# A change to a kernel

A Trainium2 kernel in Tile. Each change is traced through the code before it is run; then its result is given, and at the end why.

## The inputs

From the reference program:

~~~python
D_MODEL = 1024
BATCH = 1
SEQ = 1024
DEPTH = 2
BLOCK_Q = 128
EPS = 1e-6
NEG_INF = -1e30
ROPE_THETA = 10000.0
MLA_HEADS = 8
MLA_Q_RANK = 256
MLA_KV_RANK = 128
MLA_NOPE = 64
MLA_ROPE = 32
MLA_QK = MLA_NOPE + MLA_ROPE
MLA_V = 64
SB_HEADS = 8
SB_DIM = 64
SB_WIDTH = SB_HEADS * SB_DIM
FOX_HEADS = 16
FOX_DIM = 64
FOX_WIDTH = FOX_HEADS * FOX_DIM
D_FF = ((8 * D_MODEL // 3 + 255) // 256) * 256
EVEN_IN = MLA_Q_RANK + MLA_KV_RANK + MLA_ROPE + 3 * SB_WIDTH
EVEN_OUT = MLA_HEADS * MLA_V + SB_WIDTH
ODD_IN = 3 * FOX_WIDTH + FOX_HEADS
ODD_OUT = FOX_WIDTH
kernel_name = 'hybrid_mla_stickbreaking_fox_block'
_drawn_inputs = setup_inputs
def setup_inputs(seed: int = 0) -> dict:
    key = jax.random.key(seed)
    ks = iter(jax.random.split(key, 32))
    def dense(shape):
        return jax.random.normal(next(ks), shape, jnp.float32) * shape[0] ** -0.5
    def gain(n):
        return 1.0 + 0.1 * jax.random.normal(next(ks), (n,), jnp.float32)
    x = jax.random.normal(next(ks), (BATCH, SEQ, D_MODEL), jnp.float32)
    offsets = jax.random.randint(next(ks), (BATCH, 1), 0, SEQ, dtype=jnp.int32)
    positions = (offsets + jnp.arange(SEQ, dtype=jnp.int32)[None, :]).astype(jnp.int32)
    return {
        'x': x,
        'positions': positions,
        'l0_attn_norm': gain(D_MODEL),
        'l0_w_in': dense((D_MODEL, EVEN_IN)),
        'l0_mla_q_a_norm': gain(MLA_Q_RANK),
        'l0_mla_w_q_up': dense((MLA_Q_RANK, MLA_HEADS * MLA_QK)),
        'l0_mla_kv_a_norm': gain(MLA_KV_RANK),
        'l0_mla_w_kv_up': dense((MLA_KV_RANK, MLA_HEADS * (MLA_NOPE + MLA_V))),
        'l0_mla_q_norm': gain(MLA_QK),
        'l0_mla_k_norm': gain(MLA_QK),
        'l0_w_o': dense((EVEN_OUT, D_MODEL)),
        'l0_ffn_norm': gain(D_MODEL),
        'l0_w_gate': dense((D_MODEL, D_FF)),
        'l0_w_up': dense((D_MODEL, D_FF)),
        'l0_w_down': dense((D_FF, D_MODEL)),
        'l1_attn_norm': gain(D_MODEL),
        'l1_w_in': dense((D_MODEL, ODD_IN)),
        'l1_fox_f_bias': 3.0 + 0.5 * jax.random.normal(next(ks), (FOX_HEADS,), jnp.float32),
        'l1_fox_q_norm': gain(FOX_DIM),
        'l1_fox_k_norm': gain(FOX_DIM),
        'l1_w_o': dense((ODD_OUT, D_MODEL)),
        'l1_ffn_norm': gain(D_MODEL),
        'l1_w_gate': dense((D_MODEL, D_FF)),
        'l1_w_up': dense((D_MODEL, D_FF)),
        'l1_w_down': dense((D_FF, D_MODEL)),
    }
def setup_inputs(seed=0):
    import zlib
    import numpy as np
    out = dict(_drawn_inputs(seed))
    spreads = {}
    factors = {'l0_mla_q_a_norm': 5.447,
     'l0_mla_kv_a_norm': 3.097,
     'l0_mla_q_norm': 4.685,
     'l0_mla_k_norm': 4.721,
     'l1_attn_norm': 2.751,
     'l1_fox_q_norm': 5.196,
     'l1_fox_k_norm': 5.103}
    for name, (base, spread) in spreads.items():
        noise = np.random.default_rng([zlib.crc32(name.encode()), seed]).standard_normal(out[name].shape)
        drawn = base * np.exp(spread * noise) if base else spread * noise
        out[name] = __import__('jax').numpy.asarray(drawn.astype(out[name].dtype))
    for name, factor in factors.items():
        out[name] = (out[name] * factor).astype(out[name].dtype)
    return out
~~~

## The kernel

This version passes the check below. Parts that the changes do not touch are left out, as marked.

~~~python
import math
from contextlib import ExitStack
import numpy as np
import concourse.bass as bass
import concourse.tile as tile
from concourse import mybir
F32 = mybir.dt.float32
F32R = mybir.dt.float32r
BF16 = mybir.dt.bfloat16
I32 = mybir.dt.int32
AF = mybir.ActivationFunctionType
ALU = mybir.AluOpType
AX = mybir.AxisListType
PSUM = bass.MemoryType.PSUM
DRAM = bass.MemoryType.DRAM
P = 128
T = 1024
H = 512
EPS = 1e-6
NEG = -1e30
NB = T // P
VW = 65
DOWN = (3, 3, 3, 2)
ORDER = (1, 6, 5, 7, 2, 4, 3)
MU = (62, 2, 2)
BUFS = {"b4": 28, "TA": 3, "TB": 3, "C": 6, "hA": 2, "hB": 2, "r1": 1, "U2": 1, "U3": 1, "rs0": 1, "rs1": 1, "raw": 6, "S": 3, "wo": 5,
        "M": 2, "m8": 2, "mr": 2, "rd": 2, "rr": 2}
BANKS = {"pa": 2, "pb": 2, "pc": 2, "pd": 2}
AR = {"Sm": ("pa", "pb", "pc"), "sm": ("pa", "pb", "pc"), "St": ("pa", "pb", "pc")}
LAG = 12
RLAG = 7
MOFF = 56
PRE = 2
AMD = {(6, 0), (7, 0)}
FGT = 7
LATE = (0,)
PESQ = (0, 16)
EB4 = 3
SQT = "C"
VPRE = 6
GA = {0: (0, 2), 8: (0, 2), 16: (0, 1, 2, 3), 24: (0, 2)}
ROT = {"f": 2, "m": 2}
HK0 = (63, 70, 80)
HK1 = (127, 134, 144)
RINGS = {"T": ("TA", "TB"), "mt": ("S", "TB"), "hl": ("hA", "hB"), "hm": ("hA",), "s": ("hB", "b4"), "m": ("hA", "b4", "hB", "b4"), "f": ("hA", "b4", "hB", "b4"),
         "Ex": ("TA", "TB", "b4"), "Ey": ("TA", "TB", "raw"), "Ez": ("TA", "raw", "TB", "S"), "Eb": ("TA", "b4", "TB", "b4"),
         "ba": ("pa",), "bb": ("pb",), "bc": ("pc",), "pm": ("pd",), "mu": ("pc",), "Ss": ("pa", "pb"),
         **AR}
MAGIC = 12582912.0
PI_A, PI_B, PI_C = 6.28125, 1.9350051879882812e-3, 3.0199159819567529e-7
CST = {}
# ... lines 52 to 56 left out
CSTW = _off
CSTP = CST["ceil"][1]
class Steps:
    def __init__(self, gen, n, each):
        self.gen, self.due, self.each = gen, {}, each
        self.steps = range(0, n)
    def run(self, t):
        if t == self.steps[-1]:
            for _ in self.gen:
                pass
        elif t % self.each == 0:
            next(self.gen, None)
class Heads:
    def __init__(self, k, ph, n, lag, first, second, load, vsrc, oS, hooks={}, keep=False):
        self.hooks, self.keep = hooks, keep
        self.k, self.ph, self.n, self.lag, self.first, self.second, self.load = k, ph, n, lag, first, second, load
        self.vsrc, self.oS = vsrc, oS
        self.st, self.fix, self.due, self.ob = {}, {}, {}, {}
        self.steps = range(-3, n * NB + lag + 8 + 2 * RLAG)
    def later(self, k, f, *args):
        self.due.setdefault(self.step + k, []).append((f, args))
    def run(self, t):
        self.step = t
        k, n, st = self.k, self.n, self.st
        h, b = divmod(t + 3, NB)
        if h < n and b == 0:
            st[h] = {"h": h, "s": self}
            self.load(self, st[h], 0)
        if h < n and b == 6:
            self.load(self, st[h], 1)
        g, c = divmod(t - self.lag + VPRE, NB)
        if 0 <= g < n and c == 0 and g % 2 == 0:
            self.v = k.loadv(self.vsrc, g // 2)
        g, c = divmod(t - self.lag, NB)
        if 0 <= g < n and c == 0:
            if g % 2 == 0:
                self.o = [k.tl(x, "o") for x in (("rs0", "rs1") if g // 2 % 2 else ("U2", "U3"))]
            st[g].update(v=self.v, vi=g % 2, o=self.o, oS=self.oS[g // 2])
            st.pop(g - 2, None)
        h, b = divmod(t, NB)
        if 0 <= h < n:
            self.first(st[h], (b + ROT.get(self.ph, 0)) % NB, b)
        if 0 <= g < n:
            self.second(st[g], c)
        for f, args in self.due.pop(t, ()):
            f(*args)
        if t in self.hooks:
            self.hooks[t]()
def drive(*streams):
    at = min(s.steps[0] + o for s, o in streams)
    end = max(s.steps[-1] + o for s, o in streams)
    for t in range(at, end + 1):
        for s, o in streams:
            if t - o in s.steps:
                s.run(t - o)
    assert not any(s.due for s, _ in streams)
class Trunk:
    def __init__(self, tc, I, out):
        self.tc, self.nc, self.I, self.out = tc, tc.nc, I, out
        self.turn = {}
        self.rings = dict(RINGS)
    def tl(self, tag, name, shape=(P, H), dt=F32):
        if tag in self.rings:
            tag = self.ring(tag)
        return self.big.tile(list(shape), dt, name=name, tag=tag, bufs=BUFS[tag])
    def ring(self, name):
        tags = self.rings[name]
        self.turn[name] = n = self.turn.get(name, -1) + 1
        self.last = tags[n % len(tags)]
        return self.last
    def hl(self, name, shape=(P, 2, H), dt=F32R, ring="hl"):
        return self.tl(ring, name, shape, dt)
    def bank(self, name, shape=(P, H), ring="St"):
        return self.ps.tile(list(shape), F32, name=name, tag=self.ring(ring), bufs=BANKS[self.last])
    def split(self, hi, lo, src, sign=1.0):
        nc = self.nc
        if sign == 1.0:
            nc.scalar.activation(hi, src, AF.Copy)
            nc.vector.tensor_tensor(lo, src, hi.bitcast(F32), ALU.subtract)
        else:
            nc.scalar.activation(hi, src, AF.Copy, scale=sign)
            nc.vector.scalar_tensor_tensor(lo, src, sign, hi.bitcast(F32), ALU.mult, ALU.subtract)
    def add(self, o, a, b, pool=False):
        (self.nc.gpsimd if pool else self.nc.vector).tensor_tensor(o, a, b, ALU.add)
    def gadd(self, o, a, b, op):
        return self.nc.gpsimd.tensor_tensor(o, a, b, op)
    def load(self, dst, src):
        return self.nc.sync.dma_start(dst, src)
    def constants(self, es):
        tc, nc, I = self.tc, self.nc, self.I
        cp = self.cp
        c = cp.tile([P, CSTP], F32, name="cst")
        self.load(c, I["cst"][:, 0:CSTP])
        m = self.hl("cstm", (P, CSTW - CSTP), F32)
        self.load(m, I["cst"][:, CSTP:CSTW])
        self.c = lambda n: c[:, CST[n][0]:CST[n][1]]
        def cm(n):
            return m[:, CST[n][0] - CSTP:CST[n][1] - CSTP]
        self.ident = self.c("ident")
        self.identb = cp.tile([P, P], BF16, name="identb")
        nc.vector.tensor_copy(self.identb, self.ident)
        self.ceil = self.c("ceil")
        self.zi = cp.tile([P, H], F32, name="zi")
        nc.vector.memset(self.zi, 0.0)
        nc.vector.tensor_copy(self.zi[:, H - P:H], self.ident)
        self.maskk = cp.tile([P, 2 * P], BF16, name="maskkb")
        nc.vector.tensor_copy(self.maskk, cm("maskk"))
        self.maskq = cp.tile([P, P], BF16, name="maskqb")
        nc.vector.tensor_scalar(self.maskq, self.ceil, 0.0, None, ALU.min)
        self.blk = cp.tile([P, 2, 32], F32R, name="blkr")
        nc.vector.tensor_copy(self.blk, cm("blk").rearrange("p (a b) -> p a b", a=2))
        self.rblk = cp.tile([P, 32], F32R, name="rblkr")
        nc.vector.tensor_copy(self.rblk, cm("rblk"))
        self.kblk = cp.tile([P, 32], F32R, name="kblkr")
        nc.vector.tensor_copy(self.kblk, cm("kblk"))
        self.oner = cp.tile([P, P], F32R, name="oner")
        nc.vector.tensor_scalar(self.oner, self.ident, 0.0, 1.0, ALU.mult, ALU.add)
        self.one = self.oner.bitcast(F32)
        self.eps = cp.tile([P, 1], F32, name="eps")
        nc.vector.memset(self.eps, EPS)
        g = cp.tile([P, I["gains"].shape[1]], F32, name="gains")
        self.load(g, I["gains"])
        self.g = g
        self.gq = cp.tile([P, 3], F32, name="gq")
        nc.vector.tensor_scalar(self.gq[:, 0:2], g[:, 35:37], 96 ** -0.5, None, ALU.mult)
        nc.vector.tensor_scalar(self.gq[:, 2:3], g[:, 39:40], 0.125, None, ALU.mult)
        self.gn = cp.tile([P, 2], F32, name="gn")
        nc.vector.tensor_scalar(self.gn[:, 0:1], self.gq[:, 2:3], -1.0, None, ALU.mult)
        nc.vector.tensor_scalar(self.gn[:, 1:2], g[:, 40:41], -1.0, None, ALU.mult)
        self.half = cp.tile([P, P], F32R, name="halfr")
        nc.vector.tensor_copy(self.half, cm("half"))
        self.dr = es.enter_context(tc.tile_pool(name="dram", bufs=1, space=DRAM))
    def rstd(self, out, ps, n, tag="T"):
        nc = self.nc
        rows = ps.shape[0]
        y = self.tl(tag, "y", ps.shape)
        out = y if out is None else out
        t = self.tl(tag, "t", ps.shape)
        nc.scalar.activation(y, ps, AF.Abs_reciprocal_sqrt, bias=self.eps[0:rows], scale=1.0 / n)
        nc.vector.scalar_tensor_tensor(t, y, -0.5 / n, y, ALU.mult, ALU.mult)
        nc.vector.scalar_tensor_tensor(t, ps, n * EPS, t, ALU.add, ALU.mult)
        nc.vector.scalar_tensor_tensor(out, t, 1.5, y, ALU.add, ALU.mult)
        return out
    def xadds(self, xa, xb):
        X11, X12, X21, X22 = xa[0], xa[1], xb[0], xb[1]
        T1 = self.tl("T", "T1")
        self.gadd(T1, X12, X11, ALU.subtract)
        T2 = self.tl("T", "T2")
        self.gadd(T2, X22, T1, ALU.subtract)
        T3 = X12
        self.gadd(T3, X22, X12, ALU.subtract)
        T4 = self.tl("T", "T4")
        self.gadd(T4, T2, X21, ALU.subtract)
        return (1, X11), (6, T2), (5, T1), (7, T3), (2, X21), (4, T4), (3, X22)
    def xprep(self, X, i, xa, xb):
        self.xsplit(X, i, self.xadds(xa, xb))
    def xsplit(self, X, i, parts):
        for n, s in parts:
            t = self.tl("b4", "xo", (P, 2, H), F32R)
            X[n, i] = t
            self.split(t[:, 0], t[:, 1], s)
    def pair(self, w, nk, X, evac, first=None, acc=None):
        nc = self.nc
        raw = []
        for b in range(4):
            t = self.tl("raw", "raw", (P, 4, P))[:, 0:nk]
            self.load(t, w[:, b])
            raw.append(t)
        A11, A12, A21, A22 = raw
        def s(name):
            return self.tl("S", name, (P, 4, P))[:, 0:nk]
        S1 = s("S1")
        self.gadd(S1, A21, A22, ALU.add)
        S2 = s("S2")
        self.gadd(S2, S1, A11, ALU.subtract)
        S3 = s("S3")
        self.gadd(S3, A11, A21, ALU.subtract)
        S4 = s("S4")
        self.gadd(S4, A12, S2, ALU.subtract)
        A = {}
        src = {1: A11, 6: S2, 5: S1, 7: S3, 2: A12, 4: A22, 3: S4}
        for n in ORDER:
            t = self.tl("hl" if first and n in ORDER[5:] else "wo", "wo", (P, 2, 4, P), F32R)
            self.split(t[:, 0, 0:nk], t[:, 1, 0:nk], src[n], -1.0 if n == 4 else 1.0)
            A[n] = t
        if first or acc is None:
            r1 = self.tl("r1", "r1")
            U2 = self.tl("U2", "U2")
            U3 = self.tl("U3", "U3")
        if first:
            return self.kmajor(A, X, first, evac, r1, U2, U3)
        ba, bb, bc = [self.bank(n, ring=n) for n in ("ba", "bb", "bc")]
        def prod(n, bank, first):
            m = 0
            for k in range(nk):
                for a, b in ((0, 0), (0, 1), (1, 0)):
                    nc.tensor.matmul(bank, A[n][:, a, k], X[n, k][:, b], start=first and m == 0,
                                     stop=m == 3 * nk - 1, skip_group_check=True)
                    m += 1
        if acc is not None:
            r = {}
            def plus(ti, hf, bank):
                if (ti, hf) not in r:
                    r[ti, hf] = acc(ti, hf)
                nc.vector.tensor_tensor(r[ti, hf], bank, r[ti, hf], ALU.add)
            prod(1, ba, True)
# ... lines 263 to 268 left out
            plus(1, 1, bc)
            prod(7, bb, False)
            plus(1, 1, bb)
            evac(1, 1, r[1, 1])
            prod(2, ba, False)
            plus(0, 0, ba)
            evac(0, 0, r[0, 0])
            prod(4, bb, False)
            plus(1, 0, bb)
            evac(1, 0, r[1, 0])
            prod(3, bc, False)
            plus(0, 1, bc)
            evac(0, 1, r[0, 1])
            return
        prod(1, ba, True)
        nc.scalar.copy(r1, ba)
        prod(6, bb, True)
        nc.vector.tensor_tensor(U2, bb, r1, ALU.add)
        prod(5, bc, True)
        prod(7, bb, False)
        nc.vector.tensor_tensor(U3, bb, r1, ALU.add)
        prod(2, ba, False)
        evac(0, 0, ba, None)
        evac(1, 1, bc, U3)
        prod(4, bb, False)
        evac(1, 0, bb, r1)
        prod(3, bc, False)
        evac(0, 1, bc, U2)
    def kmajor(self, A, X, ks, evac, r1, U2, U3):
        nc = self.nc
        bank = {n: self.bank(f"P{n}", ring=r) for n, r in
                ((1, "ba"), (6, "bb"), (5, "bc"), (7, "bb"), (2, "ba"), (4, "pm"), (3, "bc"))}
        for m, k in enumerate(ks):
            for n in ORDER:
                for i, (a, b) in enumerate(((0, 0), (0, 1), (1, 0))):
                    nc.tensor.matmul(bank[n], A[n][:, a, k], X[n, k][:, b], start=m == 0 and i == 0,
                                     stop=m == len(ks) - 1 and i == 2, skip_group_check=True)
        nc.scalar.copy(r1, bank[1])
        nc.vector.tensor_tensor(U2, bank[6], r1, ALU.add)
        nc.vector.tensor_tensor(U3, bank[7], U2, ALU.add)
        evac(0, 0, bank[2], r1)
        evac(1, 1, bank[5], U3)
        nc.vector.tensor_tensor(U2, bank[5], U2, ALU.add)
        evac(1, 0, bank[4], U3)
        evac(0, 1, bank[3], U2)
    def emul(self, out, bank, add, m):
        nc = self.nc
        if add is None:
            nc.vector.tensor_tensor(out, bank, m, ALU.mult)
        else:
            nc.vector.tensor_tensor(out, bank, add, ALU.add)
            self.gadd(out, out, m, ALU.mult)
    def spill_hl(self, dst, hf, c, lo_pool=False, swap=False, ring="hl", gain=None):
        nc = self.nc
        t = self.hl("sp", ring=ring)
        hi, lo = (t[:, 1], t[:, 0]) if swap else (t[:, 0], t[:, 1])
        nc.scalar.activation(hi, c, AF.Copy, scale=1.0 if gain is None else gain)
        if gain is not None:
            nc.vector.scalar_tensor_tensor(lo, c, gain, hi.bitcast(F32), ALU.mult, ALU.subtract)
        elif lo_pool:
            self.gadd(lo, c, hi.bitcast(F32), ALU.subtract)
        else:
            nc.vector.tensor_tensor(lo, c, hi.bitcast(F32), ALU.subtract)
        nc.sync.dma_start(dst.rearrange("l p t -> p l t")[:, :, hf * H:(hf + 1) * H], t.bitcast(F32))
    def entry(self, gcol):
        return {"X": {}, "g": gcol, "rs": [self.tl(f"rs{h}", f"rs{h}", dt=F32R if gcol == 16 else F32) for h in range(2)], "n": 0}
    def absorb(self, e, i, x, out=None):
        if e["g"] not in LATE:
            self.squares(e, x, out)
        nc = self.nc
        q = []
        for a, k in enumerate((i, i + 4)):
            row = []
            pr = self.hl("xg2", dt=F32) if out == "hl" else None
            for h in range(2):
                c = x[a][h]
                y = pr[:, h] if out == "hl" else self.tl("C", "xg")
                gain = self.g[:, e["g"] + k:e["g"] + k + 1]
                if 2 * a + h in GA[e["g"]]:
                    nc.scalar.activation(y, c, AF.Copy, scale=gain)
                else:
                    nc.vector.tensor_scalar(y, c, gain, None, ALU.mult)
                row.append(y)
            q.append(row)
        self.xprep(e["X"], i, q[0], q[1])
        if e["g"] in LATE:
            self.squares(e, x, out)
        if i == 3:
            self.norms(e)
    def squares(self, e, x, out):
        nc = self.nc
        for a in range(2):
            for h in range(2):
                first = e["n"] < 2
                pe = e["g"] in PESQ
                sq = e["rs"][h] if first and not pe else self.tl(SQT if out is True else "T", "sq")
                nc.scalar.activation(sq, x[a][h], AF.Square)
                if pe:
                    if e["n"] == 0:
                        e["pm"] = self.bank("pmr", ring="pm")
                    nc.tensor.matmul(e["pm"][64 * h:64 * h + 64], self.one[:, 0:64], sq, start=first, stop=e["n"] > 13,
                                     skip_group_check=True)
                elif not first:
                    self.add(e["rs"][h], e["rs"][h], sq)
                e["n"] += 1
    def eps_rows(self, e):
        nc = self.nc
        for h in range(2):
            v = self.tl("T", "ev", (64, H))
            nc.vector.tensor_scalar(v, e["pm"][64 * h:64 * h + 64], EPS / 1024, EPS * EPS, ALU.mult, ALU.add)
            t = e["rs"][h]
            nc.scalar.copy(t[0:64], v)
            nc.vector.tensor_tensor(t[64:P], v, t[0:64].bitcast(F32), ALU.subtract)
    def from_eps(self, em):
        nc = self.nc
        out = []
        for h in range(2):
            pm = self.bank("pme", ring="pm")
            nc.tensor.matmul(pm, self.oner, em[h], start=True, stop=True)
            n = 64 * EPS
            y = self.tl("T", "ye")
            t = self.tl("T", "te")
            nc.scalar.activation(y, pm, AF.Abs_reciprocal_sqrt, scale=1.0 / n)
            nc.vector.scalar_tensor_tensor(t, y, -0.5 / n, y, ALU.mult, ALU.mult)
            nc.vector.tensor_tensor(t, pm, t, ALU.mult)
            r = self.tl(f"rs{h}", f"rs{h}")
            nc.vector.scalar_tensor_tensor(r, t, 1.5, y, ALU.add, ALU.mult)
            out.append(r)
        return out
    def norms(self, e):
        if e["g"] == 16:
            return self.eps_rows(e)
        if e["g"] in PESQ:
            r = self.rstd(None, e["pm"], 1024)
            for h in range(2):
                for b in range(2):
                    self.nc.scalar.copy(e["rs"][h][64 * b:64 * b + 64], r[64 * h:64 * h + 64])
            return
        for h in range(2):
            t = self.hl("ahl")
            self.split(t[:, 0], t[:, 1], e["rs"][h])
            pm = self.bank("pmr", ring="pm")
            self.ssq_mm(pm, self.oner, t, True, True)
            self.rstd(e["rs"][h], pm, 1024)
    def enter(self, src, gcol):
        e = self.entry(gcol)
        for i in range(4):
            q = []
            for k in (i, i + 4):
                x = self.tl("b4" if i < EB4 else "hl", "x", (P, 2, H))
                for h in range(2):
                    self.load(x[:, h], src[k * P:(k + 1) * P, h * H:(h + 1) * H])
                q.append([x[:, 0], x[:, 1]])
            self.absorb(e, i, q, True)
        return e["X"], e["rs"]
    def sq_hl(self, c):
        nc = self.nc
        sq = self.tl("T", "sqh")
        nc.scalar.activation(sq, c, AF.Square)
        t = self.hl("sqhl")
        nc.vector.tensor_copy(t[:, 0], sq)
        self.gadd(t[:, 1], sq, t[:, 0].bitcast(F32), ALU.subtract)
        return t
    def ssq_mm(self, ps, lhsT, t, start, stop):
        nc = self.nc
        nc.tensor.matmul(ps, lhsT, t[:, 0], start=start, stop=False, skip_group_check=True)
        nc.tensor.matmul(ps, lhsT, t[:, 1], start=False, stop=stop, skip_group_check=True)
    def ssq_full(self, ps, lhsT, c, start, stop, tag="T"):
        sq = self.tl(tag, "sqf")
        self.nc.scalar.activation(sq, c, AF.Square)
        self.nc.tensor.matmul(ps, lhsT.bitcast(F32), sq, start=start, stop=stop, skip_group_check=True)
    def vtile(self, ring):
        t = self.hl("vhl", (P, 4, 2, 2, VW), ring=ring)
        for l in range(2):
            self.nc.gpsimd.memset(t[:, :, :, l, 64:VW].bitcast(F32), 1.0 - l)
        return t
    def v_rows(self, dst, hf, c):
        nc = self.nc
        pm = self.bank("pmv", (P, 4, 2, 64), ring="pm")
        for b in range(4):
            nc.tensor.transpose(pm[:, b].rearrange("p a d -> p (a d)"), c[:, b * P:(b + 1) * P], self.ident)
        t = self.vtile("hl")
        nc.scalar.activation(t[:, :, :, 0, 0:64], pm, AF.Copy)
        nc.vector.tensor_tensor(t[:, :, :, 1, 0:64], pm, t[:, :, :, 0, 0:64].bitcast(F32), ALU.subtract)
        nc.sync.dma_start(dst[:, hf * 4:hf * 4 + 4], t.bitcast(F32))
    def rope_tables(self):
        nc, I, d = self.nc, self.I, self.dr
        pos = d.tile([16, T], I32, name="posr")
# ... lines 457 to 463 left out
        for name, quarter in (("cos", 1), ("sin", 0)):
            k = self.tl("T", f"k{name}", (P, P))
            nc.vector.tensor_scalar(k, ang, 0.5 / math.pi, 0.25 * quarter, ALU.mult, ALU.add)
            nc.vector.tensor_scalar(k, k, MAGIC, None, ALU.add)
            nc.vector.tensor_scalar(k, k, MAGIC, None, ALU.subtract)
            r = self.tl("T", f"r{name}", (P, 2, P))
            r0 = r[:, 0]
# ... lines 471 to 478 left out
            sc = d.tile([2, 16, T], F32, name=f"{name}d")
# ... lines 480 to 482 left out
    def rope_load(self):
        out = []
        for sc, name in zip(self.tabs, ("cos", "sin")):
            t = self.tl("b4", name, (P, T))
            for i in range(4):
                self.load(t[32 * i:32 * i + 32], sc)
            out.append(t)
        self.cos, self.sin = out
    def rotate(self, out, src, hf):
        nc = self.nc
        sl = slice(hf * H, (hf + 1) * H)
        sw = self.tl("mt", "sw")
        nc.vector.stream_shuffle(sw, src, list(range(16, 32)) + list(range(16)))
        self.gadd(sw, sw, self.sin[:, sl], ALU.mult)
        self.gadd(out, src, self.cos[:, sl], ALU.mult)
        self.gadd(out, out, sw, ALU.add)
    def layer0_in(self):
        nc, I, tc = self.nc, self.I, self.tc
        d = self.dr
        self.mq = d.tile([6, 2, P, T], F32, name="mq")
        self.mk = d.tile([6, 2, P, T], F32, name="mk")
        self.sq = d.tile([4, 2, P, T], F32, name="sq")
        self.sk = d.tile([4, 2, P, T], F32, name="sk")
        self.vS = d.tile([8, P, NB, 2, 2, VW], F32, name="vS")
        X, rs = self.enter(I["xT"], 0)
        w = I["w0in"]
        craw = d.tile([2, P, T], F32, name="craw")
        kraw = d.tile([2, P, T], F32, name="kraw")
        def ev_raw(dst):
            def f(ti, hf, bank, add):
                c = self.tl("C", "c")
                self.emul(c, bank, add, rs[hf])
                nc.sync.dma_start(dst[ti, :, hf * H:(hf + 1) * H], c)
            return f
        def ev_hl(dst, j):
            def f(ti, hf, bank, add):
                c = self.tl("C", "c")
                self.emul(c, bank, add, rs[hf])
                self.spill_hl(dst[j + ti], hf, c)
            return f
        def ev_v(j):
            def f(ti, hf, bank, add):
                c = self.tl("C", "c")
                self.emul(c, bank, add, rs[hf])
                self.v_rows(self.vS[j + ti], hf, c)
            return f
        self.pair(w[0], 4, X, ev_raw(craw), first=(0, 1, 2, 3))
        self.rope_tables()
        self.pair(w[1], 4, X, ev_raw(kraw))
        for j in (0, 2):
            self.pair(w[2 + j // 2], 4, X, ev_hl(self.sq, j))
            if j == 0:
                self.latents(craw, kraw)
        for j in (0, 2):
            self.pair(w[4 + j // 2], 4, X, ev_hl(self.sk, j))
        for j in (0, 2):
            self.pair(w[6 + j // 2], 4, X, ev_v(4 + j))
        self.craw, self.kraw = craw, kraw
    def latents(self, craw, kraw):
        nc = self.nc
        self.nS = self.dr.tile([3, 2, P, 2, H], F32, name="nS")
        for i, n, src, gcol in ((0, 2, craw, 32), (2, 1, kraw, 34)):
            for h in range(2):
                ps = self.bank("psn", ring="pm")
                cs = []
                for k in range(n):
                    c = self.tl("C", "cs")
                    self.load(c, src[k, :, h * H:(h + 1) * H])
                    self.ssq_full(ps, self.one, c, k == 0, k == n - 1)
                    cs.append(c)
                r = self.rstd(None, ps, n * P)
                for k in range(n):
                    nc.vector.scalar_tensor_tensor(cs[k], cs[k], self.g[:, gcol + k:gcol + k + 1], r, ALU.mult, ALU.mult)
# ... lines 556 to 559 left out
        nc, I = self.nc, self.I
# ... lines 561 to 578 left out
        def normed(i, n, h):
            row = []
            for k in range(n):
                t = self.tl("b4", "n", (P, 2, H), F32R)
                self.load(t.bitcast(F32), self.nS[i + k, h])
                row.append(t)
            return row
        def up(wh, rhs):
            ps = self.bank("psu", ring="mu")
            n, m = 3 * len(rhs), 0
            for k, r in enumerate(rhs):
                for a, b in ((0, 0), (0, 1), (1, 0)):
                    nc.tensor.matmul(ps, wh(a, k), r[:, b], start=m == 0, stop=m == n - 1)
                    m += 1
            return ps
        def spread(rr, j):
            pb = self.bank("pb", ring="mu")
            nc.tensor.matmul(pb, sel[:, j], rr, start=True, stop=True)
            return pb
# ... lines 598 to 617 left out
        def place(h, which, g, us, rr):
            dst = self.mq if which == 0 else self.mk
            gq = self.gq if which == 0 else self.g[:, 37:39]
            u = us[0]
            nc.vector.tensor_scalar(u, u, gq[:, 1:2], None, ALU.mult)
            self.rotate(u, u, h)
            for n in (1, 2):
                nc.vector.scalar_tensor_tensor(us[n], us[n], gq[:, 0:1], spread(rr, n), ALU.mult, ALU.mult)
                self.spill_hl(dst[2 * g + n - 1], h, us[n], lo_pool=True, ring="hm")
            nc.vector.tensor_tensor(u, u, spread(rr, 0), ALU.mult)
            self.spill_hl(dst[4 + g], h, u, lo_pool=True, ring="hm")
# ... lines 629 to 666 left out
    def layer1_in(self, e):
        nc, I, tc = self.nc, self.I, self.tc
        d = self.dr
        self.fq = d.tile([8, 2, P, T], F32, name="fq")
        self.fk = d.tile([8, 2, P, T], F32, name="fk")
        self.vF = d.tile([8, P, NB, 2, 2, VW], F32, name="vF")
        X, em = e["X"], e["rs"]
# ... lines 674 to 699 left out
        def ev_v(j):
            def f(ti, hf, bank, add):
                c = self.tl("C", "c")
                self.emul(c, bank, add, rs[hf])
                self.v_rows(self.vF[j + ti], hf, c)
            return f
# ... lines 706 to 716 left out
    def forget(self, X, rs):
        nc, I, d = self.nc, self.I, self.dr
        self.crow = d.tile([2, 16, T], F32, name="crow")
        def ft(name, shape, dt=F32):
            return self.tl("T", name, shape, dt)
        wf = self.tl("T", "wf", (P, 8, 16))
# ... lines 723 to 725 left out
        self.split(wh[:, :, 0:16], wh[:, :, 32:48], wf)
        def mm(ps, n, base, start, stop):
            for k in range(4):
                for b in range(2):
                    nc.tensor.matmul(ps, wh[:, base + k], X[n, k][:, b], start=start and k == 0 and b == 0,
                                     stop=stop and k == 3 and b == 1, skip_group_check=True)
# ... lines 732 to 740 left out
        fz = d.tile([16, T], F32, name="fz")
        flog = d.tile([16, T], F32, name="flog")
# ... lines 743 to 754 left out
        nc.scalar.activation(e, e, AF.Exp, scale=-1.0)
# ... lines 756 to 759 left out
        nc.scalar.activation(u, l, AF.Exp, scale=-1.0)
# ... lines 761 to 764 left out
        last = self.cp.tile([16, 1], F32, name="flast")
        ncr = d.tile([16, T], F32, name="ncr")
# ... lines 767 to 779 left out
        hl = ft("fchl", (P, 2, P), F32R)
        self.split(hl[:, 0], hl[:, 1], g)
        for i in range(2):
            nc.sync.dma_start(self.crow[i].rearrange("h (b t) -> (h b) t", b=NB), hl[:, i].bitcast(F32))
    def operand(self, name, lo, hi):
        t = self.tl("b4", name, (P, T), F32R)
        self.load(t[0:64].bitcast(F32), lo)
        self.load(t[64:P].bitcast(F32), hi)
        return t
    def loadv(self, src, j):
        v = []
        for b in range(0, NB, 3):
            n = min(3, NB - b)
            t = self.tl("b4", "v", (P, 3, 2, 2, VW), F32R)[:, 0:n]
            self.load(t.bitcast(F32), src[j, :, b:b + n])
            v.append(t)
        return v
    def fixed(self, s, name, h, row):
        key = (name, h % 4)
        if key not in s.fix:
            t = self.tl("b4", f"{name}{key[1]}", (P, T), F32R)
            n = P - row
            self.nc.vector.tensor_scalar(t[row:P], self.one[0:n, 0:1].broadcast_to([n, T]), 0.0, None, ALU.mult)
            s.fix[key] = t
            return t, True
        return s.fix[key], False
# ... lines 806 to 825 left out
    def mla_load(self, s, a, part):
# ... lines 827 to 830 left out
        for n, src, m in ((("QH", self.mq, 0), ("KH", self.mk, 0)) if part == 0 else
# ... lines 832 to 835 left out
            self.load(t[0:64].bitcast(F32), src[h // 2, m, r])
            self.load(t[64:96].bitcast(F32), src[4 + h // 4, m, rr])
            o[n] = t
        if part == 0:
# ... lines 840 to 843 left out
    def chunks(self, w):
        for hf in range(1 + (w > H)):
            c0 = hf * H
            c1 = min(c0 + H, w)
            yield hf, c0, c1, min(T, -(-c1 // 256) * 256)
    def scores_max(self, a, i, b):
# ... lines 850 to 853 left out
        M = a["M"]
        lhs, rhs = a["max"]
        for hf, c0, c1, e1 in self.chunks(w):
            S = self.bank("Sm", ring="Sm")
# ... lines 858 to 861 left out
            if diag:
                nc.tensor.matmul(S[:, n - P:n], self.identb, self.maskq, start=False, stop=True, skip_group_check=True)
            m = i + 4 * hf
            nc.vector.tensor_reduce(M[:, m:m + 1], S[:, 0:n], AX.X, ALU.max)
        if b == NB - 1:
# ... lines 867 to 869 left out
            mr = self.tl("mr", "mr", (NB, P), F32R)
            nc.scalar.copy(mr, pt)
            nc.scalar.dma_start(a["mrow"].bitcast(F32), mr.bitcast(F32))
    def softmax_block(self, a, j):
        nc = self.nc
        q0 = j * P
        for hf in range(q0 // H, 2):
# ... lines 877 to 880 left out
            S = self.bank("St", ring="St")
# ... lines 882 to 886 left out
            if diag:
                w = q0 + P - s
                nc.tensor.matmul(S[:, o:o + w], self.identb, self.maskk[:, 2 * P - w:2 * P], start=False, stop=True,
                                 skip_group_check=True)
            E = self.tl("T", "E")
            nc.scalar.activation(E[:, o:H], S[:, o:H], AF.Exp)
            t = self.hl("p", ring=a["s"].ph)
            ph, pl = t[:, 0], t[:, 1]
            nc.scalar.activation(ph[:, o:H], S[:, o:H], AF.Exp)
            nc.vector.tensor_tensor(pl[:, o:H], E[:, o:H], ph[:, o:H].bitcast(F32), ALU.subtract)
            a["s"].later(2, self.pv, a, j, hf, o, ph, pl)
    def pv(self, a, j, hf, o, ph, pl):
        nc = self.nc
        if j == 0 and hf == 0:
            a["O"] = [self.bank(f"O{h}", ring="pm") for h in range(2)]
        v = a["v"][j // 3][:, j % 3, a["vi"]]
        last = j == 4 * hf + 3
        for m, (l, p) in enumerate(((0, ph), (1, ph), (0, pl))):
            nc.tensor.matmul(a["O"][hf][0:VW, o:H], v[:, l], p[:, o:H], start=j == 0 and m == 0,
                             stop=last and m == 2, skip_group_check=True)
        if last:
            self.finish(a, hf)
    def finish(self, a, hf):
# ... lines 910 to 913 left out
        if a["s"].ph == "s":
            nc.scalar.copy(o[r:r + 64], O[0:64])
            if a["vi"] == 1:
                nc.sync.dma_start(a["oS"][:, cols], o)
            return
        if hf == 0:
            a["dn"] = self.tl("b4", "dn", (P, T))
        nc.scalar.copy(a["dn"][64:65, cols], O[64:65])
        nc.vector.tensor_copy(o[r:r + 64], O[0:64])
        if hf == 0:
            return
        if a["vi"] == 0:
            a["s"].rd = self.dr.tile([2, T], F32, name="rd", tag="rd", bufs=2)
# ... lines 927 to 931 left out
    def invert(self, a, rc):
        nc = self.nc
        self.tc.keep_in_program_order(nc.vector.reciprocal(rc, rc))
        rr = self.dr.tile([2, T], F32, name="rr", tag="rr", bufs=2)
        nc.gpsimd.dma_start(rr.rearrange("a (p k) -> p a k", k=NB), rc)
        rb = self.tl("b4", "rb", (P, T))
        for i in range(2):
            nc.gpsimd.dma_start(rb[64 * i:64 * i + 64], rr[i].unsqueeze(0).broadcast_to([64, T]))
        a["s"].later(RLAG, self.scale, a, rb)
    def scale(self, a, rb):
        nc = self.nc
        for hf in range(2):
            o = a["o"][hf]
            self.gadd(o, o, rb[:, hf * H:(hf + 1) * H], ALU.mult)
            if a["s"].keep and a["h"] == a["s"].n - 1:
                continue
            nc.gpsimd.dma_start(a["oS"][:, hf * H:(hf + 1) * H], o)
    def stick_load(self, s, a, part):
        if part:
            return
        h = a["h"]
        r = slice((h % 2) * 64, (h % 2) * 64 + 64)
        q, k = self.sq[h // 2], self.sk[h // 2]
        a.update(QA=self.operand("QA", q[0, r], q[1, r]),
                 KA=self.operand("KA", k[0, r], k[0, r]),
                 KB=self.operand("KB", k[1, r], k[1, r]), A={}, At={})
    def atile(self, a, i):
        n, o = {7: (0, 0), 6: (1, 0), 0: (1, 7), 5: (2, 0), 1: (2, 6), 4: (3, 0), 2: (3, 5), 3: (4, 0)}[i]
        if n not in a["At"]:
            a["At"][n] = self.tl("b4", f"A{n}", (P, T))
        a["A"][i] = a["At"][n][:, o * P:(o + i + 1) * P]
        return a["A"][i]
    def stick_block(self, a, i, b):
# ... lines 965 to 967 left out
        A = self.atile(a, i)
        om = {}
        for hf, c0, c1, e1 in self.chunks(w):
            S = self.bank("Sz", ring="Ss")
            for t, n in ((a["KA"], 0), (a["KB"], 1)):
                nc.tensor.matmul(S[:, 0:e1 - c0], a["QA"][:, i * P:(i + 1) * P], t[:, c0:e1], start=n == 0,
                                 stop=n == 1, skip_group_check=True)
            nc.scalar.activation(A[:, c0:c1], S[:, 0:c1 - c0], AF.Sigmoid, scale=0.125)
            om[hf] = self.tl("TA", "om")
            nc.scalar.activation(om[hf][:, 0:c1 - c0], S[:, 0:c1 - c0], AF.Sigmoid, scale=-0.125)
        up = None
        for hf, c0, c1, e1 in reversed(list(self.chunks(w))):
            R = self.tl("C", "R")
# ... lines 981 to 990 left out
    def stick_out(self, a, j):
        nc = self.nc
        for hf in range(j // 4, 2):
            S = self.bank("Sa", ring="Ss")
            i0 = max(j, 4 * hf)
            o = (i0 - 4 * hf) * P
            for i in range(i0, 4 * hf + 4):
                nc.tensor.transpose(S[:, (i - 4 * hf) * P:(i - 4 * hf + 1) * P], a["A"][i][:, j * P:(j + 1) * P],
                                        self.ident)
            t = self.hl("p", ring=a["s"].ph)
            ph, pl = t[:, 0], t[:, 1]
            self.split(ph[:, o:H], pl[:, o:H], S[:, o:H])
            a["s"].later(1, self.pv, a, j, hf, o, ph, pl)
    def out_x(self, X, oS, i, last=None):
        q = []
        for k in (2 * i, 2 * i + 1):
            if last is not None and k % 2:
                q.append(last)
                continue
            x = self.tl("b4", "o2", (P, T))
            self.load(x, oS[k])
            q.append((x[:, 0:H], x[:, H:T]))
        self.xprep(X, i, q[0], q[1])
    def out_proj(self, w, X, res, dst, e, order):
        nc = self.nc
        for p in range(4):
            got = {}
            def place(ti, hf):
                return slice((p + 4 * ti) * P, (p + 4 * ti + 1) * P), slice(hf * H, (hf + 1) * H)
            def start(ti, hf):
                if ti not in got:
                    got[ti] = self.hl("res", dt=F32)
                r = got[ti][:, hf]
                self.load(r, res[place(ti, hf)])
                return r
            def done(ti, hf, r):
                nc.sync.dma_start(dst[place(ti, hf)], r)
                got[ti, hf] = r
            def f(ti, hf, bank, add):
                r = start(ti, hf)
                if add is not None:
                    self.gadd(r, r, add, ALU.add)
                nc.vector.tensor_tensor(r, bank, r, ALU.add)
                done(ti, hf, r)
            if p == 0:
                self.pair(w[p], 4, X, f, first=order)
            else:
                self.pair(w[p], 4, X, done, acc=start)
            self.absorb(e, p, [[got[t, h] for h in range(2)] for t in range(2)])
    def ffn(self, l, e, src, dst, nxt):
        nc, I = self.nc, self.I
        hS = self.dr.tile([22, P, T], F32, name=f"hS{l}")
        X, rs = e["X"], e["rs"]
        wg, wu = I[f"w{l}g"], I[f"w{l}u"]
        early = []
        def hadds(i):
            q = []
            for k in (2 * i, 2 * i + 1):
                t = self.hl("hld", dt=F32)
                self.load(t.rearrange("p a b -> p (a b)"), hS[k])
                q.append((t[:, 0], t[:, 1]))
            return self.xadds(*q)
        for i in range(11):
            s2 = {}
            def fg(ti, hf, bank, add):
                c = self.tl("C", "s")
                self.emul(c, bank, add, rs[hf])
                nc.scalar.activation(c, c, AF.Silu)
                self.gadd(c, c, rs[hf], ALU.mult)
                s2[ti, hf] = c
            def fu(ti, hf, bank, add):
                s = s2[ti, hf]
                if add is None:
                    nc.vector.tensor_tensor(s, bank, s, ALU.mult)
                else:
                    u = self.tl("T", "u")
                    nc.vector.tensor_tensor(u, bank, add, ALU.add)
                    self.gadd(s, s, u, ALU.mult)
                nc.sync.dma_start(hS[2 * i + ti, :, hf * H:(hf + 1) * H], s)
            self.pair(wg[i], 4, X, fg, first=i == 0 and (0, 1, 2, 3))
            if i == 10:
                for k in range(PRE):
                    early.append(hadds(k))
            self.pair(wu[i], 4, X, fu)
        acc = {}
        base = 0
        for c, nk in enumerate(DOWN):
            X = {}
            for i in range(nk):
                self.xsplit(X, i, early.pop(0) if early else hadds(base + i))
            end = c == len(DOWN) - 1
            for p in range(4):
                got = {}
                def place(ti, hf):
                    return slice((p + 4 * ti) * P, (p + 4 * ti + 1) * P), slice(hf * H, (hf + 1) * H)
                def start(ti, hf):
                    key = (p, ti, hf)
                    if c == 0:
                        if p == 0 or (p == 1 and ti == 0):
                            acc[key] = self.tl("C", "acc")
                        else:
                            if (p, ti, 1 - hf) not in acc:
                                acc[p, ti] = self.tl("b4", "acc2", (P, 2, H))
                            acc[key] = acc[p, ti][:, hf]
                        self.load(acc[key], src[place(ti, hf)])
                    return acc[key]
                def done(ti, hf, r):
                    if end:
                        nc.sync.dma_start(dst[place(ti, hf)], r)
                        got[ti, hf] = r
                def f(ti, hf, bank, add):
                    r = start(ti, hf)
                    if add is not None:
                        self.gadd(r, r, add, ALU.add)
                    nc.vector.tensor_tensor(r, bank, r, ALU.add)
                    done(ti, hf, r)
                if p == 0:
                    self.pair(I[f"w{l}d{c}"][p], nk, X, f, first=tuple(range(nk)))
                else:
                    self.pair(I[f"w{l}d{c}"][p], nk, X, done, acc=start)
                if end and nxt is not None:
                    self.absorb(nxt, p, [[got[t, h] for h in range(2)] for t in range(2)], "hl")
            base += nk
    def run(self):
        tc, nc, I = self.tc, self.nc, self.I
        with ExitStack() as es:
            self.cp = es.enter_context(tc.tile_pool(name="const", bufs=1))
            self.big = es.enter_context(tc.tile_pool(name="big", bufs=1))
            self.ps = es.enter_context(tc.tile_pool(name="psum", bufs=1, space=PSUM))
            self.constants(es)
            d = self.dr
            self.rows = d.tile([4, T], F32, name="rows")
            nc.sync.dma_start(self.rows, I["rows"])
            oS = d.tile([8, P, T], F32, name="oS0")
            x1 = d.tile([T, T], F32, name="x1")
            x2 = d.tile([T, T], F32, name="x2")
            x3 = d.tile([T, T], F32, name="x3")
            oS1 = d.tile([8, P, T], F32, name="oS1")
            self.layer0_in()
            X = {}
            m = Heads(self, "m", 8, LAG, self.scores_max, self.softmax_block, self.mla_load, self.vS, oS, {
                HK0[0]: lambda: self.out_x(X, oS, 2), HK0[1]: lambda: self.out_x(X, oS, 3), HK0[2]: lambda: self.out_x(X, oS, 0)},
                True)
            drive((Steps(self.mla_up(), MU[0], MU[1]), MU[2]),
                  (Heads(self, "s", 8, 8, self.stick_block, self.stick_out, self.stick_load, self.vS[4:8], oS[4:8]), 0),
                  (m, MOFF))
            self.out_x(X, oS, 1, m.o)
            e = self.entry(8)
            self.out_proj(I["w0o"], X, I["xT"], x1, e, (2, 3, 0, 1))
            n = self.entry(16)
            self.ffn(0, e, x1, x2, n)
            self.layer1_in(n)
            X = {}
            m = Heads(self, "f", 16, LAG, self.scores_max, self.softmax_block, self.fox_load, self.vF, oS1, {
                HK1[0]: lambda: self.out_x(X, oS1, 0), HK1[1]: lambda: self.out_x(X, oS1, 1),
                HK1[2]: lambda: self.out_x(X, oS1, 2)}, True)
            drive((m, 0))
            self.out_x(X, oS1, 3, m.o)
            e = self.entry(24)
            self.out_proj(I["w1o"], X, x2, x3, e, (0, 1, 2, 3))
            self.ffn(1, e, x3, self.out, None)
def _pairs(W, tiles, kt1, kt2):
    ks1 = np.concatenate([np.arange(k * P, (k + 1) * P) for k in kt1])
    ks2 = np.concatenate([np.arange(k * P, (k + 1) * P) for k in kt2])
    out = np.empty((len(tiles), P, 4, len(kt1), P), W.dtype)
    for i, (c1, c2) in enumerate(tiles):
        for b, (c, ks) in enumerate(((c1, ks1), (c1, ks2), (c2, ks1), (c2, ks2))):
            out[i, :, b] = W[ks][:, c].reshape(len(kt1), P, P).transpose(1, 0, 2)
    return out
def _cols(start):
    return np.arange(start, start + P)
def _constants():
    c = np.zeros((P, CSTW), np.float32)
    def put(n, a):
        c[:, CST[n][0]:CST[n][1]] = a.reshape(P, -1)
# ... lines 1166 to 1178 left out
def layouts(a):
    W = {k: np.asarray(v) for k, v in a.items()}
    o = {"xT": np.ascontiguousarray(W["x"][0].T), "positions": W["positions"], "cst": _constants(),
         "rows": np.repeat(np.array([[1.0], [1.0], [-1.0], [0.0]], np.float32), T, 1)}
    lo, hi = [0, 1, 2, 3], [4, 5, 6, 7]
    kr = np.tile(np.arange(384, 416), 4)
    tiles = [(_cols(0), _cols(128)), (_cols(256), kr)]
    tiles += [(_cols(416 + 256 * i), _cols(416 + 256 * i + 128)) for i in range(6)]
    o["w0in"] = _pairs(W["l0_w_in"], tiles, lo, hi)
    nope = np.concatenate([np.arange(96 * h, 96 * h + 64) for h in range(8)])
    rope = np.concatenate([np.arange(96 * h + 64, 96 * h + 96) for h in range(8)])
# ... lines 1190 to 1192 left out
    o["wkvup"] = np.ascontiguousarray(W["l0_mla_w_kv_up"][:, np.concatenate([kn, kn + 64])])
    o["w1in"] = _pairs(W["l1_w_in"], [(_cols(256 * i), _cols(256 * i + 128)) for i in range(12)], lo, hi)
    o["w1f"] = np.ascontiguousarray(W["l1_w_in"][:, 3072:3088].reshape(8, P, 16).transpose(1, 0, 2))
    out_tiles = [(_cols(P * p), _cols(P * (p + 4))) for p in range(4)]
    for l in range(2):
        o[f"w{l}o"] = _pairs(W[f"l{l}_w_o"], out_tiles, [0, 2, 4, 6], [1, 3, 5, 7])
        ff = [(_cols(256 * i), _cols(256 * i + 128)) for i in range(11)]
        o[f"w{l}g"] = _pairs(W[f"l{l}_w_gate"], ff, lo, hi)
        o[f"w{l}u"] = _pairs(W[f"l{l}_w_up"], ff, lo, hi)
        b = 0
        for c, nk in enumerate(DOWN):
            o[f"w{l}d{c}"] = _pairs(W[f"l{l}_w_down"], out_tiles, [2 * (b + i) for i in range(nk)],
                                    [2 * (b + i) + 1 for i in range(nk)])
            b += nk
    g = np.zeros((P, 42), np.float32)
    def tall(n):
        return W[n].reshape(-1, P).T
# ... lines 1210 to 1212 left out
    for c, n in ((35, "l0_mla_q_norm"), (37, "l0_mla_k_norm")):
        g[:, c] = np.tile(W[n][:64], 2)
        g[:, c + 1] = np.tile(W[n][64:], 4)
    g[:, 39], g[:, 40] = np.tile(W["l1_fox_q_norm"], 2), np.tile(W["l1_fox_k_norm"], 2)
# ... lines 1217 to 1225 left out
def kernel(**inputs):
    import concourse.bacc as _bacc
    from concourse.bass_utils import run_bass_kernel_spmd as _run
    nc = _bacc.Bacc("TRN2", target_bir_lowering=False, num_devices=1)
    arrays, I = {}, {}
    for name, a in layouts(inputs).items():
        arrays[f"in_{name}_dram"] = a
        I[name] = nc.dram_tensor(f"in_{name}_dram", a.shape, mybir.dt.from_np(a.dtype), kind="ExternalInput").ap()
    out = nc.dram_tensor("out_0_dram", (T, T), F32, kind="ExternalOutput").ap()
# ... lines 1235 to 1239 left out
~~~

## The check

Each version is built for the chip and then run in the instruction-level simulator with its race detector on. The run must end, and the outputs must be finite and agree with the reference within bounds. A version can fail by a data race, a semaphore race, a deadlock, NaN or inf, wrong values, a read of memory that it has not written, or a refusal by the build. The simulator fills memory that was never written with NaN and refuses most reads of bytes that still belong to an earlier tile. Tile gives a tile its slot at its first write; tiles of one tag take their slots in the order in which the code first writes them, while other ready work may be reordered; a deadlock over slots is found when the kernel is built. The race detector takes semaphore waits and drains, with what follows from them, as order. Queue order serves between TensorE's matmuls and transposes, except in the row-tile case below; on another engine it does not order a compute instruction's write after an earlier compute instruction's read, whatever the distance. It also counts as data races, when nothing orders them, two engines on one PSUM bank and 32-partition quadrant, reads included; two matmuls from different row tiles of one tiling mode into one bank and quadrant; and two Pool instructions in which different Q7 cores both read or both write the same 16 partitions, the cores being counted from each operand's start partition. A wait on an engine's compute instruction covers its earlier compute instructions. Most reads of SBUF or PSUM bytes last written under another tensor's name are refused, padding included.

## Change 1, to the kernel above

~~~diff
--- before.py
+++ after.py
@@ -128,8 +128,17 @@
         return self.tl(ring, name, shape, dt)
     def bank(self, name, shape=(P, H), ring="St"):
         return self.ps.tile(list(shape), F32, name=name, tag=self.ring(ring), bufs=BANKS[self.last])
-    def split(self, hi, lo, src, sign=1.0):
-        nc = self.nc
+    def split(self, hi, lo, src, sign=1.0, ps=False):
+        nc = self.nc
+        if ps:
+            nc.scalar.activation(hi, src, AF.Copy, scale=sign)
+            b = self.bank("hp", tuple(src.shape), ring="pm")
+            nc.scalar.copy(b, hi.bitcast(F32))
+            if sign == 1.0:
+                nc.vector.tensor_tensor(lo, src, b, ALU.subtract)
+            else:
+                nc.vector.scalar_tensor_tensor(lo, src, sign, b, ALU.mult, ALU.subtract)
+            return
         if sign == 1.0:
             nc.scalar.activation(hi, src, AF.Copy)
             nc.vector.tensor_tensor(lo, src, hi.bitcast(F32), ALU.subtract)
@@ -208,14 +217,14 @@
         T4 = self.tl("T", "T4")
         self.gadd(T4, T2, X21, ALU.subtract)
         return (1, X11), (6, T2), (5, T1), (7, T3), (2, X21), (4, T4), (3, X22)
-    def xprep(self, X, i, xa, xb):
-        self.xsplit(X, i, self.xadds(xa, xb))
-    def xsplit(self, X, i, parts):
+    def xprep(self, X, i, xa, xb, ps=False):
+        self.xsplit(X, i, self.xadds(xa, xb), ps)
+    def xsplit(self, X, i, parts, ps=False):
         for n, s in parts:
             t = self.tl("b4", "xo", (P, 2, H), F32R)
             X[n, i] = t
-            self.split(t[:, 0], t[:, 1], s)
-    def pair(self, w, nk, X, evac, first=None, acc=None):
+            self.split(t[:, 0], t[:, 1], s, ps=ps)
+    def pair(self, w, nk, X, evac, first=None, acc=None, ps=False):
         nc = self.nc
         raw = []
         for b in range(4):
@@ -237,7 +246,7 @@
         src = {1: A11, 6: S2, 5: S1, 7: S3, 2: A12, 4: A22, 3: S4}
         for n in ORDER:
             t = self.tl("hl" if first and n in ORDER[5:] else "wo", "wo", (P, 2, 4, P), F32R)
-            self.split(t[:, 0, 0:nk], t[:, 1, 0:nk], src[n], -1.0 if n == 4 else 1.0)
+            self.split(t[:, 0, 0:nk], t[:, 1, 0:nk], src[n], -1.0 if n == 4 else 1.0, ps)
             A[n] = t
         if first or acc is None:
             r1 = self.tl("r1", "r1")
@@ -332,7 +341,7 @@
         nc.sync.dma_start(dst.rearrange("l p t -> p l t")[:, :, hf * H:(hf + 1) * H], t.bitcast(F32))
     def entry(self, gcol):
         return {"X": {}, "g": gcol, "rs": [self.tl(f"rs{h}", f"rs{h}", dt=F32R if gcol == 16 else F32) for h in range(2)], "n": 0}
-    def absorb(self, e, i, x, out=None):
+    def absorb(self, e, i, x, out=None, ps=False):
         if e["g"] not in LATE:
             self.squares(e, x, out)
         nc = self.nc
@@ -350,7 +359,7 @@
                     nc.vector.tensor_scalar(y, c, gain, None, ALU.mult)
                 row.append(y)
             q.append(row)
-        self.xprep(e["X"], i, q[0], q[1])
+        self.xprep(e["X"], i, q[0], q[1], ps)
         if e["g"] in LATE:
             self.squares(e, x, out)
         if i == 3:
@@ -1035,7 +1044,7 @@
             if p == 0:
                 self.pair(w[p], 4, X, f, first=order)
             else:
-                self.pair(w[p], 4, X, done, acc=start)
+                self.pair(w[p], 4, X, done, acc=start, ps=True)
             self.absorb(e, p, [[got[t, h] for h in range(2)] for t in range(2)])
     def ffn(self, l, e, src, dst, nxt):
         nc, I = self.nc, self.I
@@ -1077,7 +1086,7 @@
         for c, nk in enumerate(DOWN):
             X = {}
             for i in range(nk):
-                self.xsplit(X, i, early.pop(0) if early else hadds(base + i))
+                self.xsplit(X, i, early.pop(0) if early else hadds(base + i), True)
             end = c == len(DOWN) - 1
             for p in range(4):
                 got = {}
@@ -1107,7 +1116,7 @@
                 if p == 0:
                     self.pair(I[f"w{l}d{c}"][p], nk, X, f, first=tuple(range(nk)))
                 else:
-                    self.pair(I[f"w{l}d{c}"][p], nk, X, done, acc=start)
+                    self.pair(I[f"w{l}d{c}"][p], nk, X, done, acc=start, ps=True)
                 if end and nxt is not None:
                     self.absorb(nxt, p, [[got[t, h] for h in range(2)] for t in range(2)], "hl")
             base += nk
~~~

### Trace

1. The diff, hunk by hunk.
- `split` gains `ps`. With it: ACT writes `hi`, ACT copies `hi` into a new PSUM tile `hp` (ring `pm`, tag `pd`, 2 banks), and DVE forms `lo` from `src` and `b`.
- `xprep` and `xsplit` pass `ps` on; their X tiles stay in `b4`.
- `pair` gains `ps` and passes it to the seven weight splits (`wo`, sources in `raw` and `S`).
- `absorb` gains `ps`, passed to `xprep`.
- `out_proj`: `ps=True` for p = 1..3.
- `ffn`: `xsplit(..., True)` for each down chunk, and `ps=True` for the down pairs with p = 1..3.

2. Arguments and shapes. `self.split(hi, lo, src, sign, ps)` is positional and matches the signature. `self.bank` uses `self.ps`, an attribute, so the parameter does not shadow it. In `xsplit`, `src` is [128, 512]: 2048 bytes, exactly one bank. In `pair`, `src` is [128, nk, 128]: nk = 4 gives 2048 bytes, nk = 3 gives 1536, nk = 2 gives 1024. `t[:, 0, 0:nk]` has the same shape. Lines 263 to 268 inside `pair` are left out, but they sit in the product section after the splits. No printed call passes `ps` to `absorb`, so that path keeps the old branch.

3. Operand rules. `nc.scalar.copy(b, hi.bitcast(F32))` reads SBUF and writes fp32 to PSUM from ACT; the Trainium skill's PSUM page allows 4-byte writes from ScalarE. The DVE op takes `src` and `b`. Could `src` also be PSUM, giving two PSUM inputs, the second read as zeros? In `hadds` the sources are `hld` halves and `T` tiles; in `pair` they are A11, A12, A22 (`raw`) and S2, S1, S3, S4 (`S`). All are SBUF, so exactly one input is PSUM. No Pool instruction touches `b`, and no DMA does.

4. Values. For sign 1.0: hi = rounded(src), b holds the same fp32 number, lo = src - b. For n = 4: `hi` = rounded(-A22), `b` equals it, and `scalar_tensor_tensor(lo, src, -1, b, mult, subtract)` gives -A22 - hi. Both equal the old branches. `AF.Copy` with `scale=1.0` is the same function. The whole of `b` is written before it is read, under its own name; nothing reads the padding for nk < 4. The in-place `T3 = X12` is made in `xadds` before any split, as before.

5. Orders around one bank. ACT writes `hp`, DVE reads it: Tile tracks that read-after-write. The next `hp` in that slot is an ACT write after a DVE read, another engine, and it is ordered by the slot release. P4 of `kmajor` is a TensorE write that may reuse the slot: it waits for the DVE reader likewise, and its first matmul has `start=m == 0 and i == 0`, so old has_written bits do not matter. In the other direction P4 is read by DVE in `evac(1, 0, bank[4], U3)`, then released. Two live `pd` tiles occupy different banks, so ACT on one and DVE or PE on the other is no collision. ACT reading its own fresh `hi` is a tracked same-engine dependency.

6. Does a long-lived `pd` tile starve `hp`? In layer 0's last down chunk (c = 3), `absorb(nxt, p, ...)` has g = 16, which is in `PESQ`. At p = 0, `e["pm"] = self.bank("pmr", ring="pm")` is first written; it is accumulated through e["n"] = 15 at p = 3 and read in `eps_rows`. Meanwhile pairs p = 1, 2, 3 write 7 `hp` tiles each, 21 in all, under the same tag with 2 slots. `pmr` occupies one slot; `hp` number 1 takes the other. `hp` number 2 needs a slot: if slots were given strictly in turn, it would need `pmr`'s, and `pmr` ends only after pair 3, which needs `hp` number 2. That would be a cycle.

7. Test of strict rotation against the passing code. `b4` has 28 slots. In c = 0 the X tiles take 21; `acc2` takes 5 (p = 1 ti 1; p = 2 and 3, both ti) and these live until c = 3. Numbering from zero in strict rotation: X 0..20, acc2 21..25, chunk 1's X 26, 27, 0..18, chunk 2's X 19, 20, 21. Slot 21 holds a live `acc2`, so strict rotation would hang the passing kernel; another starting number shifts all slots equally. The slots therefore come from whatever is free, which agrees with the allocator's free pool. So `hp` number 2 takes the slot of `hp` number 1 once DVE has read it. That reader depends only on `src`, `hi`, `lo` and `b`, never on `pmr`. The suspicion closes: serial, but moving.

8. Are two `pd` tiles ever held while `hp` is asked for? In c = 3 p = 0, P4 ends in its evacuation before the absorb's `pmr` in code order, and it does not wait for any p = 1 work. Attention's O0 and O1 are closed by `finish`, before `out_proj`. In `out_proj` e is 8 or 24, neither in `PESQ`; `norms` takes short `pmr` tiles after p = 3's splits. At most one slot is held long.

9. New first-write order on `pd`. P4 of each down chunk now comes after 7 * nk `hp` tiles (21, 21, 21, 14). Those need `b4` slots for `hi`, freed by the previous chunk's pair 3, which does not need the new P4. For c = 0, the two `early` hadds hold six `T` tiles (T1, T2, T4 twice) while `fu` of wu[10] wants `u`. The X splits need `b4`: prods 1, 6, 5, 7 and 2 of wu[10] free 20 of 28 slots before prod 3 needs `evac(1, 1, bc, U3)`. The early splits then run, with `pd` idle for their `hp`, and free `T`. No cycle is added.

10. In c = 3 the `b4` count at absorb p = 1 is 14 X + 5 acc2 + 7 + 7 = 33, less what has been released, above 28, so those splits wait for X freed in pair 3. Do pair 2 and pair 3's `hp` wait on those? No: `absorb` uses the old branch, with no `hp`. The only absorb tile in the `pd` order is `pmr`, first written at p = 0 from p = 0 results. In `out_proj`, X fills 28 `b4` slots and absorb 0 waits for prod 1 of p = 3; that product's weights need `hp` tiles depending only on `raw`, `S` and `wo`. This closes too.

11. Space: PSUM tags stay at 2 each over four tags, 8 banks; SBUF does not grow.

12. Weighing. Operands, values and bank orders are sound. The riskiest new access is the `hp` write by `nc.scalar.copy(b, hi.bitcast(F32))` in pairs 1..3 while `pmr` is held; it is closed by `nc.vector.tensor_tensor(lo, src, b, ALU.subtract)` (for n = 4 by `scalar_tensor_tensor`) releasing the other `pd` slot each time. What remains is slot behaviour not fully printed. The forecast is a pass, probably with some serialisation.

Verdict before the run: it passes the check (chance of passing: 86 in 100).

### Result

The version passed the check.

## Why change 1 passed

A near version deadlocked:

~~~text
DeadlockException: Deadlock detected!
Tile raw_6956 (needed by I-6957, InstDMACopy from kernel.py::153) is waiting for a slot of tag 'raw' (without tag= or offset=, a tile's tag is its name) of pool 'big' (bufs=6); all of that tag's slots are held by raw_6731, raw_6733, raw_6737, raw_6950, raw_6952, raw_6954.
Tile S4_6745 (needed by I-6746, InstTensorTensor from kernel.py::151) is waiting for a slot of tag 'S' of pool 'big' (bufs=3); all of that tag's slots are held by S1_6739, S2_6741, S3_6743.
[cut]
~~~

From that version to this one:

~~~diff
--- before.py
+++ after.py
@@ -1046,5 +1046,5 @@
             else:
                 self.pair(w[p], 4, X, done, acc=start, ps=True)
-            self.absorb(e, p, [[got[t, h] for h in range(2)] for t in range(2)], ps=True)
+            self.absorb(e, p, [[got[t, h] for h in range(2)] for t in range(2)])
     def ffn(self, l, e, src, dst, nxt):
         nc, I = self.nc, self.I
@@ -1119,5 +1119,5 @@
                     self.pair(I[f"w{l}d{c}"][p], nk, X, done, acc=start, ps=True)
                 if end and nxt is not None:
-                    self.absorb(nxt, p, [[got[t, h] for h in range(2)] for t in range(2)], "hl", ps=True)
+                    self.absorb(nxt, p, [[got[t, h] for h in range(2)] for t in range(2)], "hl")
             base += nk
     def run(self):
~~~

The rule is the stated Tile rule that tiles of one tag are first written in code order. In `out_proj`, X fills all 28 `b4` slots (4 × 7), so the `xo` tiles of `absorb` for p = 0 get none until products of pair 3 release X. `self.xprep(e["X"], i, q[0], q[1], ps)` receives the default `ps=False`, so these delayed splits ask for no `hp`. The `hp` tiles of pairs 1 to 3 need only `raw`, `S` and `wo` data, so `pd` keeps moving.

The near version passed `ps=True` there. The first `hp` of absorb 0 then needs its `hi`, that `hi` needs a `b4` slot, that slot needs pair 3, and every later pair's `hp` is queued behind it.

The message fits: S1, S2 and S3 are held while S4 waits. Three `raw` tiles of one pair stay held (likely A11, A12, A22), with three of the next, so the fourth has no slot. That is a pair whose weight splits never finish, likely p = 1 of the first `out_proj`. The printed part of the message names neither `pd` nor the call; the rest is cut.

The second hunk has a like hazard: 14 X, 5 `acc2` and 7 + 7 `xo` make 33 against 28. That hunk alone: not run.

On a chip. No chip run of this version is shown, and a pass in the simulator leaves that open.

The trace in hindsight. The forecast was right. Step 10 decided it: `absorb` uses the old branch, so no `hp` waits on a `b4` slot that only a later pair frees. Step 12 names `pmr` beside the `hp` tiles as the riskiest place, while the near run shows that the `absorb` splits were the place that breaks. The pass settles the doubt of steps 6 to 8 for this build: `pmr` held in one `pd` slot did not stop the rest. Step 2 places the left-out lines 263 to 268 correctly: they are marked between `prod(1, ba, True)` and `plus(1, 1, bc)`, after the splits. Step 12 leaves slot behaviour open.

To carry over. When a split gains a temporary in a shared ring, check for each caller whether its output tile waits on slots that only later code frees, because later temporaries of that tag queue behind it in first-write order.
